# A change to a kernel

A Trainium2 kernel in Tile. Each change is traced through the code before it is run; then its result is given, and at the end why.

## The inputs

From the reference program:

~~~python
D_MODEL = 1024
BATCH = 1
SEQ = 1024
DEPTH = 1
DEC_BATCH = 8
DEC_SEQ = 8
PAST_LEN = 512
PAGE_SIZE = 128
HEAD_DIM = 64
D_MIX = D_MODEL
H_NSA = (D_MIX // 2) // HEAD_DIM
H_FOX = (D_MIX // 2) // HEAD_DIM
G_NSA = 2
R_NSA = H_NSA // G_NSA
CMP_LEN = 32
CMP_STRIDE = 16
CMP_HID = 2 * HEAD_DIM
SEL_BLOCK = 64
SEL_TOP = 16
WINDOW = 512
Q_BLOCK = 128
ROPE_THETA = 10000.0
EPS = 1e-6
NEG = -1e30
FORCED = 1e4
SIZES = [H_NSA * HEAD_DIM] + [G_NSA * HEAD_DIM] * 6 + [3 * H_NSA, H_NSA * HEAD_DIM] + [H_FOX * HEAD_DIM] * 3 + [H_FOX, H_FOX * HEAD_DIM]
SPLIT_POINTS = tuple(int(v) for v in np.cumsum(SIZES)[:-1])
N_IN = int(sum(SIZES))
kernel_name = 'nsa_fox_hymba_decode_step'
~~~

The reference program's inputs, by name, type and shape:

~~~text
x_prompt: float32 [1, 1024, 1024]
x_sample: float32 [8, 8, 1024]
cache_nsa_cmp_kv: float32 [1, 40, 128, 2, 2, 64]
cache_nsa_slc_kv: float32 [1, 40, 128, 2, 2, 64]
cache_nsa_win_kv: float32 [1, 8, 512, 2, 2, 64]
cache_fox_kv: float32 [1, 40, 128, 2, 8, 64]
cache_fox_logf: float32 [1, 40, 128, 8]
page_table: int32 [8, 4]
g_norm: float32 [1, 1024]
w_in: float32 [1, 1024, 3872]
b_f: float32 [1, 8]
gq_a: float32 [1, 64]
gk_cmp: float32 [1, 64]
gk_slc: float32 [1, 64]
gk_win: float32 [1, 64]
pe_cmp_k: float32 [1, 32, 64]
pe_cmp_v: float32 [1, 32, 64]
w_cmp1_k: float32 [1, 32, 64, 128]
w_cmp2_k: float32 [1, 128, 64]
w_cmp1_v: float32 [1, 32, 64, 128]
w_cmp2_v: float32 [1, 128, 64]
gq_b: float32 [1, 64]
gk_b: float32 [1, 64]
w_out: float32 [1, 1024, 1024]
~~~

## The kernel

This version passes the check below. Parts that the changes do not touch are left out, as marked.

~~~python
import math
from contextlib import ExitStack
import numpy as np
import concourse.bass as bass
import concourse.tile as tile
from concourse import mybir
from concourse.bass import ds
from concourse._compat import with_exitstack
F32 = mybir.dt.float32
F32R = mybir.dt.float32r
F16 = mybir.dt.float16
BF16 = mybir.dt.bfloat16
# ... lines 13 to 16 left out
PSUM = bass.MemoryType.PSUM
D = 1024
NT = 8
# ... lines 20 to 23 left out
NEG = -1e30
SHIFT = 5.5
TINY = 1e-30
def shape_constants():
    c = {}
    ident = np.eye(128, dtype=np.float32)
    tri = (np.arange(128)[:, None] <= np.arange(128)[None, :]).astype(np.float32)
    c["c_ident"] = ident
    c["c_tri"] = np.concatenate([tri, np.ones((128, 384), np.float32)], 1)
    dm = np.where(np.arange(128)[None, :] > np.arange(128)[:, None], NEG, 0).astype(np.float32)
    fm = np.where(np.arange(128)[None, :] < np.arange(128)[:, None], NEG, 0).astype(np.float32)
    c["c_mask"] = np.concatenate([dm, fm], 1)
    q = np.arange(T).reshape(NT, 128)
    st = np.where(np.arange(63)[None, None, :] * 16 + 31 <= q[:, :, None], 0, NEG).astype(np.float32)
    half = np.concatenate([st.reshape(T, 63).T, np.full((1, T), NEG, np.float32)], 0)
    c["c_stairt"] = np.concatenate([half, half], 0)
    st[:, :, 0] = 0
    st = np.concatenate([st, np.full((NT, 128, 1), NEG, np.float32)], 2)
    c["c_stair"] = np.ascontiguousarray(st.transpose(1, 0, 2))
# ... lines 43 to 70 left out
    c["c_rope"] = cs
    return c
def bc(ap, shape):
    return ap.to_broadcast(shape)
@with_exitstack
def layer_kernel(ctx, tc, a, o):
    nc = tc.nc
    P = ctx.enter_context(tc.tile_pool(name="const", bufs=1))
    SX = ctx.enter_context(ExitStack())
    SC = ctx.enter_context(ExitStack())
# ... lines 81 to 83 left out
    ident = P.tile([128, 128], F32, name="ident")
    ones = P.tile([128, 128], F32, name="ones")
# ... lines 86 to 88 left out
    nc.vector.memset(nhalf, -0.5)
    va16 = P.tile([128, NT, 4, 130], F16, name="va16")
    gate = P.tile([128, 9, 8, 3], F32, name="gate")
    fbx = P.tile([128, 9, 8], F32, name="fbx")
    logf = P.tile([128, 9, 8], F32, name="logf")
    gains = P.tile([128, 6, 64], F32, name="gains")
    bfb = P.tile([128, 8], F32, name="bfb")
    maskb = P.tile([128, 256], BF16, name="maskb")
    maskw = P.tile([128, 512], BF16, name="maskw")
    PJ = P
    identb = P.tile([128, 128], BF16, name="identb")
    vsc = P.tile([128, 4, 2], F32, name="vsc")
    zs = P.tile([128, 4], F32, name="zs")
    qs = P.tile([64, 2, 8, 64], F32, name="qs")
    nc.vector.memset(va16[:, :, :, 64:65], 1.0)
    ck_p = P.tile([63, 2, 64], F32, name="ck_p")
    cv_p = P.tile([63, 2, 65], F32, name="cv_p")
    nc.gpsimd.memset(cv_p[:, :, 64:65], 1.0)
    nc.vector.memset(fbx, 0.0)
    nc.vector.memset(gate, 0.0)
    X = SX.enter_context(tc.tile_pool(name="xt", bufs=1, side="right", reuse_waits="tile"))
    C = SC.enter_context(tc.tile_pool(name="cmp", bufs=1, reuse_waits="tile"))
    W = SX.enter_context(tc.tile_pool(name="w", bufs=2, side="right", reuse_waits="tile"))
    B = S1.enter_context(tc.tile_pool(name="work", bufs=2, side="right", reuse_waits="tile"))
    PS = S1.enter_context(tc.tile_pool(name="ps", bufs=1, space=PSUM))
    rope = B.tile([128, 9, 2, 32], F32, name="rope", bufs=1)
# ... lines 115 to 136 stand in the diff
        nc.gpsimd.tensor_tensor(st[:n, 0:1], st[:n, 1:2], nhalf[:n, 0:1], op=ALU.pow)
        nc.vector.scalar_tensor_tensor(sq[:n], x[:n], st[:n, 0:1], gb[:n], op0=ALU.mult, op1=ALU.mult)
        for h in range(2):
            p = PS.tile([128, 4, 128], F32, name="tr", bufs=2)
            for i in range(4):
                kt = 4 * h + i
                nc.tensor.transpose(p[:, i, :n], sq[:n, kt * 128:(kt + 1) * 128], ident[:n, :n])
            if t < NT:
                hi, lo = (z[:, 4 * h:4 * h + 4, t * 128:(t + 1) * 128] for z in (xth, xtl))
            else:
                hi, lo = (xts[:, 4 * h:4 * h + 4, z * 64:(z + 1) * 64] for z in (0, 1))
            nc.scalar.activation(hi, p[:, :, :n], AF.Copy)
            nc.vector.tensor_sub(lo, p[:, :, :n], hi)
    bank = {"tr": ("ctr", 1), "acc": ("acc", 4, 288), "ws": 2}
    w_in = a["w_in"][0].rearrange("(kt p) n -> p kt n", p=128)
    def load_w(cols, vcols=None, vi=None, split=None):
        n = sum(c1 - c0 for c0, c1 in cols)
        sv = W.tile([128, 24], F32, name="vst", bufs=3)
        un = W.tile([128, 4], F32, name="un", bufs=3)
        parts, st = [], []
        v0 = vcols.start if vcols is not None and vcols.start else n
        spans = [(slice(0, n), 0)] if vcols is None else [(vcols, 4)] + ([(slice(0, v0), 0)] if v0 < n else []) + (
            [(slice(vcols.stop, n), 8)] if vcols.stop < n else [])
        used = max(x for _, x in spans) + 4
        if vcols is not None and v0 == n:
            nc.gpsimd.memset(sv[:, 0:4], 0.0)
        for q in range(4):
# ... lines 164 to 168 left out
            sq = W.tile([128, 2, 288], F16, name="vsq", bufs=1)
            for c, x in spans:
                nc.scalar.activation(sq[:, :, c], s[:, :, c], AF.Square, accum_out=sv[:, x + q:x + q + 1])
            st.append(s)
        p = PS.tile([128, 12], F32, name="tr", bufs=bank["ws"])
        nc.tensor.matmul(p[:, 0:used], ones, sv[:, 0:used], start=True, stop=True)
# ... lines 175 to 179 left out
        for q in range(4):
            w = W.tile([128, 2, 2, 288], F16, name="wsp", bufs=8)
            hi, lo = (w[:, z, :, :n] for z in (0, 1))
            s = st[q][:, :, :n]
            if q % 2 if split is None else split:
# ... lines 185 to 195 left out
        if vcols is not None:
# ... lines 197 to 207 left out
    def project(w, n, t):
        ps = PS.tile([128, bank["acc"][2]], F32, name=bank["acc"][0], bufs=bank["acc"][1])
        if t < NT:
            for k in range(KT):
                for j, (x, i) in enumerate(((xth, 0), (xth, 1), (xtl, 0))):
# ... lines 213 to 216 left out
        lo = B.tile([64, 288], F32, name="slo", bufs=1)
        nc.scalar.activation(lo[:, :n], ps[64:128, :n], AF.Copy)
        s = B.tile([64, 288], F32, name="ssum", bufs=1)
# ... lines 220 to 223 left out
    def rms_scale(src, n, h, un):
        sq = B.tile([128, 4, 64], F32, name="nsq")
        ss = B.tile([128, 2, 4], F32, name="nss")
        nc.scalar.activation(sq[:n, :h], src, AF.Square)
        nc.vector.tensor_reduce(out=ss[:n, 0, :h], in_=sq[:n, :h], axis=AX.X, op=ALU.add)
# ... lines 229 to 231 left out
    def rotate(src, n, h, tab, t, dst):
        u = B.tile([128, 4, 64], F32, name="ropea")
        v = B.tile([128, 4, 64], F32, name="ropeb")
# ... lines 235 to 239 left out
    def norm_rotate(src, n, h, tab, t, dst, un):
        r = rms_scale(src, n, h, un)
        x = B.tile([128, 4, 64], F32, name="nx", bufs=1)
# ... lines 243 to 249 left out
    def rope_table(k, un):
        if k is None:
            r = B.tile([128, 9, 2, 64], F32, name="rt", bufs=1)
            for j in range(2):
                nc.gpsimd.tensor_scalar(r[:, :, 0, j * 32:(j + 1) * 32], rope[:, :, 0, :], un[:, 0:1], None, op0=ALU.mult)
            nc.vector.tensor_scalar(r[:, :, 1, 0:32], rope[:, :, 1, :], un[:, 0:1], -1.0, op0=ALU.mult, op1=ALU.mult)
            nc.gpsimd.tensor_scalar(r[:, :, 1, 32:64], rope[:, :, 1, :], un[:, 0:1], None, op0=ALU.mult)
            return r
        r = B.tile([128, 9, 2, 64], F32, name="rt", bufs=1)
        g1 = bc(gains[:, k, None, 0:32], [128, 9, 32])
        g2 = bc(gains[:, k, None, 32:64], [128, 9, 32])
        nc.vector.tensor_tensor(r[:, :, 0, 0:32], rope[:, :, 0, :], g1, op=ALU.mult)
        nc.vector.tensor_tensor(r[:, :, 0, 32:64], rope[:, :, 0, :], g2, op=ALU.mult)
        nc.vector.scalar_tensor_tensor(r[:, :, 1, 0:32], rope[:, :, 1, :], -1.0, g2, op0=ALU.mult, op1=ALU.mult)
        nc.vector.tensor_tensor(r[:, :, 1, 32:64], rope[:, :, 1, :], g1, op=ALU.mult)
# ... lines 265 to 280 left out
    def kv_tile(n):
        x = B.tile([128, 4, 64], F32, name="kv", bufs=3)
        return x
    def flat(ap):
        return ap.rearrange("p h d -> p (h d)")
    def do_cmp(ps, n, t, tab, un):
# ... lines 287 to 290 left out
        store("cmp", t, flat(kv[:n]), n)
    def do_kv(ps, n, t, tab, kind, i, un):
# ... lines 293 to 297 left out
        if t < NT:
            split_v(s[:, 2:4], va16[:, t, 2 * i:2 * i + 2], un)
            if kind == "slc":
                store("slc", t, flat(kv), n)
            elif t >= 4:
                nc.sync.dma_start(p_win[(t - 4) * 128:(t - 3) * 128], flat(kv))
            else:
                nc.sync.dma_start(kpark[t], flat(kd))
        elif kind == "slc":
            store("slc", t, flat(kv[:n]), n)
        else:
            nc.sync.dma_start(wpark, flat(kv[:n]))
            for b in range(NB):
                nc.sync.dma_start(s_win[b, 504:512], flat(kv[b * 8:b * 8 + 8]))
# ... lines 312 to 314 left out
    def do_qa(ps, n, t, tab, c, un):
        s = heads(ps[:n, 0:256], 4)
        if t < NT:
            q = kv_tile(n)
            norm_rotate(s, n, 4, tab, t, q[:], un)
            nc.sync.dma_start(qpark[t, :, 256 * c:256 * c + 256], flat(q))
        else:
            norm_rotate(s, n, 4, tab, t, qs[:, 0].rearrange("p (r g) d -> p g r d", g=2)[:, c], un)
    def do_kb(ps, n, t, c, un):
        dst = kv_tile(n)[:n]
        norm_gain(heads(ps[:n, 0:256], 4), n, 4, 4, dst, un)
        store("fox", t, flat(dst), n, 256 * c)
# ... lines 327 to 331 left out
    def do_vb(ps, n, t, c, un):
# ... lines 333 to 335 left out
        if t < NT:
            split_v(s, vb16[:, t, 4 * c:4 * c + 4], un)
        store("fox", t, flat(kv[:n]), n, 512 + 256 * c)
# ... lines 339 to 346 left out
    def do_z(ps, n, t, c, un):
# ... lines 348 to 350 left out
        th = B.tile([128, 256], F32, name="zt", tag="ropea")
        z = B.tile([128, 256], F32, name="z", tag="ropeb")
# ... lines 353 to 355 left out
    ptab = P.tile([1, 32], I32, name="ptab")
    page_regs = {}
    def page(b, j):
        if (b, j) not in page_regs:
            page_regs[b, j] = nc.sync.value_load(ptab[0:1, 4 * b + j:4 * b + j + 1], min_val=0,
                                                 max_val=a["cache_fox_kv"].shape[1] - 1)
        return page_regs[b, j]
    c_s = [C.tile([31, NB, 2, 64], F32, name=f"c_s{kv}") for kv in range(2)]
    cmp_pages = a["cache_nsa_cmp_kv"][0].rearrange("n (m p) s g d -> n m p (s g) d", p=2)
    cmp_prompt = o["p_cmp"][0, 0].rearrange("(a m p) s g d -> a m p (s g) d", a=4, p=2)
    cw2 = C.tile([128, 2, 64], F32, name="cw2")
    cbias = C.tile([128, 2, 2], F32, name="cbias")
    cw = []
    def cmp_weights():
        cw.append(C.tile([128, 2, 16, 128], F32, name="cw", tag="vb16"))
# ... lines 371 to 377 left out
    def cmp_hidden(acc, kv, n, dst):
        t = C.tile([128, 130], F32, name="hth", bufs=1)
        u = C.tile([128, 130], F32, name="hb", bufs=1)
# ... lines 381 to 383 left out
    def cmp_norm(src, n, h, dst):
        sq = C.tile([64, 4, 64], F32, name="csq", tag="ksp", bufs=1)
        ss = C.tile([64, 2, 4], F32, name="css")
        nc.scalar.activation(sq[:n, :h], src, AF.Square)
        nc.vector.tensor_reduce(out=ss[:n, 0, :h], in_=sq[:n, :h], axis=AX.X, op=ALU.add)
        nc.gpsimd.tensor_scalar(ss[:n, 1, :h], ss[:n, 0, :h], 1.0 / 64, EPS, op0=ALU.mult, op1=ALU.add)
        nc.gpsimd.tensor_tensor(ss[:n, 0, :h], ss[:n, 1, :h], nhalf[:n, :h], op=ALU.pow)
        for k in range(h):
            nc.vector.scalar_tensor_tensor(dst[:, k], src[:, k], ss[:n, 0, k:k + 1], gains[:n, 5, :],
                                           op0=ALU.mult, op1=ALU.mult)
    def cmp_pairs(loads, dst):
        st = []
        for load in loads:
            x = C.tile([128, 4, 2, 64], F32, name="cpair", bufs=4)
            load(x)
            st.append(x)
        for kv in range(2):
            p = PS.tile([128, 2, 2, 128], F32, name="ctr", bufs=1)
            for j in range(2):
                for g in range(2):
                    nc.tensor.transpose(p[:, j, g], st[j][:, 2 * kv + g].rearrange("m p d -> m (p d)"), ident)
            for g in range(2):
                nc.scalar.activation(dst(kv, g), p[:, :, g].rearrange("p j (c r) -> p r j c", r=8), AF.Copy)
    def cmp_acc(kv, n, view):
        acc = PS.tile([128, 256], F32, name="sa", bufs=1)
        for i in range(16):
            h, r = divmod(i, 8)
            nc.tensor.matmul(acc[:, 0:n], cw[0][:, kv, i], view(h, r), start=(i == 0), stop=(i == 15))
# ... lines 412 to 418 stand in the diff
            nc.sync.dma_start(pet[16 * kv:16 * kv + 16], (a["pe_cmp_k"], a["pe_cmp_v"])[kv][0].rearrange("(s p) d -> s (p d)", p=2))
        p = PS.tile([128, 2, 2, 128], F32, name="ctr", bufs=1)
        nc.tensor.transpose(p[:, 0, 0, 0:32], pet, ident[0:32, 0:32])
        for kv in range(2):
            nc.scalar.activation(cx[kv][:, :, 132:134],
                                 p[:, 0, 0, 16 * kv:16 * kv + 16].rearrange("p (h r) -> p r h", h=2), AF.Copy)
        def load(k):
            def f(x):
                for p in range(2):
                    nc.sync.dma_start(x[:, :, p], cmp_prompt[k, :, p])
            return f
        for q in range(2):
            cmp_pairs([load(2 * q), load(2 * q + 1)],
                      lambda kv, g: cx[kv][:, :, g * 66 + 32 * q:g * 66 + 32 * q + 32].rearrange("p r (j c) -> p r j c", j=2))
        for kv in range(2):
            acc = cmp_acc(kv, 133, lambda h, r: cx[kv][:, r, h:h + 133])
            nc.scalar.activation(cbias[:, kv, 0:1], acc[:, 132:133], AF.Copy)
            nc.scalar.activation(cbias[:, kv, 1:2], acc[:, 132:133], AF.Copy, scale=0.5)
            hs = C.tile([128, 130], F32, name="chs", tag="qsp", bufs=1)
            cmp_hidden(acc[:, 0:130], kv, 130, hs)
            p = PS.tile([128, 2, 2, 128], F32, name="ctr", bufs=1)
            pv_ = p[0:63, 0].rearrange("p a b -> p (a b)")[:, 0:128].rearrange("p (g d) -> p g d", g=2)
            for g in range(2):
                nc.tensor.matmul(pv_[:, g], hs[:, g * 66:g * 66 + 63], cw2[:, kv], start=True, stop=True)
            if kv == 0:
                cmp_norm(pv_, 63, 2, ck_p)
            else:
                nc.scalar.activation(cv_p[:, :, 0:64], pv_, AF.Copy)
    def cmp_cached(q):
        cy = [C.tile([128, 8, 4, 34], F32, name=f"cy{kv}", tag=f"cy{kv}") for kv in range(2)]
# ... lines 449 to 460 left out
        for kv in range(2):
            acc = cmp_acc(kv, 128, lambda h, r: cy[kv][:, r, :, h:h + 32])
            hs = C.tile([128, 130], F32, name="chs", tag="qsp", bufs=1)
            cmp_hidden(acc[:, 0:128], kv, 128, hs[:, 0:128])
            p = PS.tile([128, 2, 2, 128], F32, name="ctr", bufs=1)
# ... lines 466 to 476 left out
    def sample_compressed():
        qbn = C.tile([128, NB, 64], F32, name="qbn", tag="cpair", bufs=4)
        nc.gpsimd.memset(qbn, 0.0)
        p = PS.tile([128, 512], F32, name="ctr", bufs=1)
        pq = p[:, 0:256].rearrange("p (r b t) -> p r b t", r=4, b=8)
        for r in range(4):
            nc.tensor.transpose(p[:, r * 64:(r + 1) * 64], flat(qs[:, 0, 2 * r:2 * r + 2]), ident[0:64, 0:64])
# ... lines 484 to 487 left out
        kct = C.tile([128, NB, 32], F32, name="kct", tag="cpair", bufs=4)
        p = PS.tile([128, 512], F32, name="ctr", bufs=1)
        for b in range(NB):
            nc.tensor.transpose(p[:, b * 32:b * 32 + 31], flat(c_s[0][:, b]), ident[0:31, 0:31])
        pk = p[:, 0:256].rearrange("p (b n) -> p b n", b=NB)
        nc.scalar.activation(kct[:, :, 0:31], pk[:, :, 0:31], AF.Copy)
        p = PS.tile([128, 256], F32, name="sa", bufs=1)
# ... lines 495 to 497 left out
        cp = C.tile([64, NB, 32], F32, name="ccp", tag="cpair", bufs=4)
        cl = C.tile([64, 3, NB], F32, name="ccl", bufs=1)
# ... lines 500 to 505 left out
        p = PS.tile([128, 512], F32, name="ctr", bufs=1)
        for b in range(NB):
            nc.tensor.transpose(p[0:31, b * 64:(b + 1) * 64], cp[:, b, 0:31], ident[0:64, 0:64])
        cpt = C.tile([31, NB, 64], F32, name="ccpt", tag="cy0")
        nc.scalar.activation(cpt.rearrange("p b r -> p (b r)"), p[0:31], AF.Copy)
        oc = C.tile([64, NB, 64], F32, name="coc", tag="cy1")
        for q in range(4):
            p = PS.tile([128, 256], F32, name="sa", bufs=1)
# ... lines 514 to 519 left out
        p = PS.tile([128, 512], F32, name="ctr", bufs=1)
        for b in range(NB):
            nc.tensor.transpose(p[0:64, b * 64:(b + 1) * 64], oc[:, b], ident[0:64, 0:64])
        o0 = C.tile([64, 8, 64], F32, name="o0", tag="cpair", bufs=4)
        nc.scalar.activation(o0.rearrange("d h (b t) -> d b h t", b=NB),
                             p[0:64].rearrange("d (b h t) -> d b h t", b=NB, h=8), AF.Copy)
        nc.sync.dma_start(otpark, o0)
    def finish_gates():
        nc.vector.tensor_scalar(gate, gate, 1.0, 0.5, op0=ALU.add, op1=ALU.mult)
        for k in range(2):
            gk = gate[:, 0:NT, :, 1 + k]
            nc.vector.tensor_scalar(gk, gk, vsc[:, k, 1:2], None, op0=ALU.mult)
        lw = B.tile([128, 5, 72], F32, name="lw", tag="rt", bufs=1)
        x = fbx.rearrange("p t h -> p (t h)")
        nc.vector.scalar_tensor_tensor(lw[:, 0], x, -1.0, x, op0=ALU.mult, op1=ALU.max)
        nc.scalar.activation(lw[:, 1], lw[:, 0], AF.Exp, scale=-1.0)
        nc.vector.tensor_scalar(lw[:, 2], lw[:, 1], 2.0, None, op0=ALU.add)
        nc.vector.reciprocal(lw[:, 2], lw[:, 2])
        nc.vector.tensor_tensor(lw[:, 1], lw[:, 1], lw[:, 2], op=ALU.mult)
        nc.vector.tensor_tensor(lw[:, 2], lw[:, 1], lw[:, 1], op=ALU.mult)
        nc.vector.tensor_scalar(lw[:, 3], lw[:, 2], 1.0 / 17, None, op0=ALU.mult)
        for k in (15, 13, 11, 9, 7, 5, 3):
            nc.vector.scalar_tensor_tensor(lw[:, 3], lw[:, 3], 1.0 / k, lw[:, 2], op0=ALU.add, op1=ALU.mult)
        nc.vector.scalar_tensor_tensor(lw[:, 3], lw[:, 3], 1.0, lw[:, 1], op0=ALU.add, op1=ALU.mult)
        nc.vector.tensor_scalar(lw[:, 4], x, 0.0, None, op0=ALU.min)
        nc.vector.scalar_tensor_tensor(logf.rearrange("p t h -> p (t h)"), lw[:, 3], -2.0, lw[:, 4],
                                       op0=ALU.mult, op1=ALU.add)
        nc.sync.dma_start(o["p_logf"][0, 0].rearrange("(t p) h -> p t h", p=128), logf[:, 0:8])
        nc.sync.dma_start(o["s_logf"][0].rearrange("b t h -> (b t) h"), logf[0:64, 8])
    cpark = nc.dram_tensor("cpark", (2, 8, T), F32).ap()
    km, qm, k1, q1 = [], [], [], []
# ... lines 551 to 559 stand in the diff
        pc = PS.tile([128, NT, 8], F32, name="ctr", bufs=1)
        nc.tensor.matmul(pc, tri, logf[:, 0:NT], start=True, stop=False)
        for j in range(NT - 1):
            nc.tensor.matmul(pc[:, j + 1:], ones, bc(logf[:, j:j + 1], [128, NT - 1 - j, 8]),
                             start=False, stop=(j == NT - 2))
        nch = C.tile([128, NT, 16], F32R, name="nch")
        nc.scalar.activation(nch[:, :, 0:8], pc, AF.Copy, scale=-1.0)
        nc.vector.scalar_tensor_tensor(nch[:, :, 8:16], pc, -1.0, f32(nch[:, :, 0:8]), op0=ALU.mult, op1=ALU.subtract)
        for h in range(2):
            p = PS.tile([128, 512], F32, name="ctr", bufs=1)
            for t in range(4):
                nc.tensor.transpose(p[0:16, t * 128:(t + 1) * 128], f32(nch[:, 4 * h + t]), ident)
            cdec = C.tile([16, 512], F32R, name="cdec", tag="ksp", bufs=1)
            nc.scalar.activation(cdec, p[0:16], AF.Copy)
            nc.sync.dma_start(cpark.rearrange("x h t -> (x h) t")[:, 512 * h:512 * h + 512], f32(cdec))
    lp = P.tile([128, 4, NB, 8], F32, name="slp")
    def load_logf():
        logf_pages = a["cache_fox_logf"][0]
        for b in range(NB):
            for j in range(4):
                nc.sync.dma_start(lp[:, j, b], logf_pages[ds(page(b, j), 1)].rearrange("o t h -> (o t) h"))
    def fox_first():
        fox_operands(C, ("c_s0", "c_s1", "cy0", "cy1"))
        fox_load(0)
        fox_prep(0)
    def split_heads(src, hi, lo):
        nc.scalar.activation(hi, src, AF.Copy)
        nc.gpsimd.tensor_sub(lo, src, f32(hi))
    def transposed(sc):
        p = PS.tile([128, 4, 128], F32, name=bank["tr"][0], bufs=bank["tr"][1])
        for t in range(4):
            nc.tensor.transpose(p[:, t], f32(sc[:, t]), ident)
# ... lines 592 to 594 left out
    def fox_load(h):
        kq[h] = kq[h + 1] = r = []
        for src in (kfox[:, :, 0], qbpark):
            for j in range(2):
                x = C.tile([128, 4, 2, 64], F32, name="kql", tag="cpair", bufs=4)
                nc.sync.dma_start(x, src[:, 4 * j:4 * j + 4, h:h + 2])
                r.append(x)
    def fox_prep(h):
        i = h % 2
        nc.sync.dma_start(f32(km[i][64:66]), cpark[:, h])
        for j in range(2):
            c = slice(512 * j, 512 * j + 512)
            ks = C.tile([128, 4, 128], F32R, name="ksp", bufs=1)
            split_heads(kq[h][j][:, :, h % 2], ks[:, :, 0:64], ks[:, :, 64:128])
            nc.scalar.activation(k1[i][:, c], transposed(ks), AF.Copy)
            qsp = C.tile([128, 4, 128], F32R, name="qsp", bufs=1)
            split_heads(kq[h][2 + j][:, :, h % 2], qsp[:, :, 64:128], qsp[:, :, 0:64])
            nc.vector.tensor_copy(q1[i][:, c], transposed(qsp))
        nc.sync.dma_start(f32(km[i][0:64]), f32(k1[i][0:64]))
        nc.sync.dma_start(f32(qm[i][0:64]), f32(q1[i][64:128]))
# ... lines 615 to 625 left out
    def pv(po, hi, lo, blocks, v, first, last):
        for x, (b, s) in enumerate(blocks):
            c = slice(b * 128, b * 128 + 128)
# ... lines 629 to 633 left out
    def put_max(m, rows, q, cols):
        n, k = m.shape[1], m.shape[1] // 4
        p = PM.tile([128, 128], F32, name=bank["smax"][0], bufs=bank["smax"][1])
        nc.tensor.transpose(p[0:n], m, ident)
# ... lines 638 to 642 left out
    def causal_max(s, m0, m):
        junk = PJ.tile([128, 512], BF16, name="junk", bufs=1)
        n = s.shape[1]
        nc.vector.tensor_tensor_reduce(out=junk[:, :n], in0=s, in1=maskw[:, 512 - n:512], scale=1.0, scalar=m0,
                                       op0=ALU.add, op1=ALU.max, accum_out=m)
    def fox_max(h, c):
# ... lines 649 to 651 left out
        for x in range(4):
            t = 4 * c + x
            for s in range(c + 1):
# ... lines 655 to 657 left out
                nc.tensor.matmul(p[:, :n], qm[i][0:66, t * 128:(t + 1) * 128], km[i][0:66, k0 * 128:k0 * 128 + n],
# ... lines 659 to 662 left out
                    nc.vector.tensor_reduce(out=mst[:, s, x:x + 1], in_=p[:, :n], axis=AX.X, op=ALU.max)
        put_max(m, 96, qm[i], slice(512 * c, 512 * c + 512))
    def fox_attend(h, c):
        i = h % 2
        po = PM.tile([128, 4, 65], F32, name="pv", bufs=bank["pv"][1])
        last = 4 * c + 3
        for j in range(last + 1):
            x0 = max(0, j - 4 * c)
            cols = slice(512 * c + 128 * x0, 512 * c + 512)
            n = 512 - 128 * x0
            ps = PM.tile([128, 512], F32, name="st", bufs=2)
            nc.tensor.matmul(ps[:, :n], km[i][0:97, j * 128:(j + 1) * 128], qm[i][0:97, cols], start=True, stop=False)
            nc.tensor.matmul(ps[:, :n], k1[i][:, j * 128:(j + 1) * 128], q1[i][:, cols], start=False, stop=j < 4 * c)
            if j >= 4 * c:
                nc.tensor.matmul(ps[:, 0:128], identb, maskb[:, 128:256], start=False, stop=True)
            hi, lo = exp_split(ps, 128, n)
            pv(po, hi, lo, [(x - x0, x) for x in range(x0, 4)], vb16[:, j, h], j == 0, j == last)
            fill(rate)
        l = B2.tile([128, 2, 4], F32, name="l")
        nc.vector.reciprocal(l[:, 1], po[:, :, 64])
        nc.vector.tensor_scalar(l[:, 0], l[:, 1], vsc[:, 2 + h // 4, 1:2], None, op0=ALU.mult)
        if i == 0:
            obt[c] = B2.tile([128, 4, 2, 64], F32, name="obt")
        nc.vector.tensor_tensor(obt[c][:, :, i], po[:, :, 0:64], bc(l[:, 0, :, None], [128, 4, 64]), op=ALU.mult)
        if i:
# ... lines 688 to 697 stand in the diff
    chunks += [("kb", [(2328, 2584)], 0), ("kb", [(2584, 2840)], 1)]
    chunks += [("qb", [(1816, 2072)], 0), ("qb", [(2072, 2328)], 1)]
    chunks += [("vb", [(2840, 3096)], 0), ("vb", [(3096, 3352)], 1)]
    chunks += [("z", [(1304, 1560)], 0), ("z", [(1560, 1816)], 1), ("z", [(3360, 3616)], 2), ("z", [(3616, 3872)], 3)]
    tabs = {"cmp": None, "slc": 1, "win": 2, "qa": 0}
    background = {1: [cmp_weights, cmp_prompt_tokens], 2: [lambda: cmp_cached(0)], 3: [lambda: cmp_cached(1)],
                  4: [lambda: cmp_cached(2)], 5: [lambda: cmp_cached(3)], 6: [sample_compressed],
                  7: [setup_masks, finish_gates], 8: [fox_decay, load_logf], 9: [fox_first]}
    win_rows = a["cache_nsa_win_kv"][0].rearrange("b t s g d -> b t (s g d)")
    def load_chunk(ci):
        kind, cols, c = chunks[ci]
        vi = {"slc": 0, "win": 1, "vb": 2 + c}.get(kind)
        return load_w(cols, None if vi is None else slice(128, 256) if vi < 2 else slice(0, 256), vi,
                      True if kind == "z" else None)
    def project_chunk(ci, tab, wn):
        kind, cols, c = chunks[ci]
        w, n, un = wn
        if kind in tabs and c == 0:
            tab[:] = [rope_table(tabs[kind], un)]
        for t in range(9):
# ... lines 718 to 723 stand in the diff
                do_cmp(ps, r, t, tab[0], un)
            elif kind in ("slc", "win"):
                do_kv(ps, r, t, tab[0], kind, 0 if kind == "slc" else 1, un)
                if kind == "win":
                    do_gates(ps, r, t, un)
            elif kind == "qa":
                do_qa(ps, r, t, tab[0], c, un)
            elif kind == "kb":
                do_kb(ps, r, t, c, un)
            elif kind == "qb":
                do_qb(ps, r, t, c, un)
            elif kind == "vb":
                do_vb(ps, r, t, c, un)
            else:
# ... lines 738 to 751 stand in the diff
        nc.tensor.matmul(p[:, 0:8], ones, g8[:, 1], start=True, stop=True)
# ... lines 753 to 770 stand in the diff
            nc.vector.tensor_scalar(gains[:, i, :], gains[:, i, :], 0.125, None, op0=ALU.mult)
    tab = []
    first_loads()
    x_tile(0)
    setup()
    loaded = load_chunk(0)
    for ci in range(11):
        if ci == 9:
            vb16 = C.tile([128, NT, 8, 130], F16, name="vb16", tag="vb16")
            nc.vector.memset(vb16[:, :, :, 64:65], 1.0)
        w = loaded
        for t in project_chunk(ci, tab, w):
            if t == 1:
                loaded = load_chunk(ci + 1)
            if t == 3:
                for f in background.get(ci, ()):
                    f()
    S1.close()
    PM = ctx.enter_context(tc.tile_pool(name="psm", bufs=1, space=PSUM, reuse_waits="tile"))
    SP = ctx.enter_context(ExitStack())
    PS = SP.enter_context(tc.tile_pool(name="ps2", bufs=1, space=PSUM, reuse_waits="tile"))
    bank.update({"smax": ("smax", 2), "tr": ("tr", 1), "acc": ("acc", 2, 512), "pv": ("pv", 1), "ws": 1})
    C2 = SC.enter_context(tc.tile_pool(name="fxc", bufs=1, reuse_waits="tile"))
    B2 = SC.enter_context(tc.tile_pool(name="fxw", bufs=2, reuse_waits="tile"))
    S2 = ctx.enter_context(ExitStack())
    B = S2.enter_context(tc.tile_pool(name="work2", bufs=2, side="right", reuse_waits="tile"))
    BE = B2
    fox_operands(C2, ("km1", "qm1", "k11", "q11"))
    def rest():
        w = loaded
        for ci in range(11, 15):
            n = None
            for t in project_chunk(ci, tab, w):
                if t == 1 and ci < 14:
                    n = load_chunk(ci + 1)
# ... lines 806 to 837 left out
    PS = ctx.enter_context(tc.tile_pool(name="ps3", bufs=1, space=PSUM, reuse_waits="tile"))
    SMAX, PV, CTR = 2, 1, 3
# ... lines 840 to 867 left out
    def nsa_keys(t):
        ks = B2.tile([128, 4, 128], F32R, name="nks", bufs=1)
        kn = B2.tile([128, 4, 64], F32, name="kn")
        nc.sync.dma_start(flat(kn[:, 0:2]), outs["slc"][0][t * 128:(t + 1) * 128, 0:128])
        nc.sync.dma_start(flat(kn[:, 2:4]), p_win[(t - 4) * 128:(t - 3) * 128, 0:128] if t >= 4 else kpark[t])
        split_heads(kn, ks[:, :, 0:64], ks[:, :, 64:128])
        p = turned(t)
        for i in range(4):
            nc.tensor.transpose(p[:, i * 128:(i + 1) * 128], f32(ks[:, i]), ident)
        pk = p.rearrange("p (i n) -> p i n", i=4)
        c = slice(t * 128, (t + 1) * 128)
        nc.scalar.activation(k1a[:, :, c], pk, AF.Copy)
        nc.sync.dma_start(f32(kma[0:64, :, c]), f32(k1a[0:64, :, c]))
    def nsa_queries(t):
# ... lines 882 to 886 left out
        for g in range(2):
            p = turned(t)
            for i in range(4):
                nc.tensor.transpose(p[:, i * 128:(i + 1) * 128], f32(qsp[:, 4 * g + i]), ident)
            q1 = B2.tile([128, 512], F32R, name="nq1", bufs=4)
            qm = B2.tile([128, 512], F32R, name="nqm", bufs=4)
            nc.gpsimd.memset(qm[64:67].bitcast(F32), 0.0)
            nc.scalar.activation(q1, p, AF.Copy)
            nc.sync.dma_start(f32(qm[0:64]), f32(q1[64:128]))
            r.append((q1, qm))
        return r
    def nsa_max(g, t, qm):
        m = B2.tile([128, 3, 4], F32, name="nm")
        m2 = B2.tile([128, 2, 4], F32, name="nm2")
        for k in range(2):
# ... lines 902 to 905 left out
            for s, (j0, j1) in enumerate(parts):
                n = (j1 - j0) * 128
                c = 512 // n
                for r0 in range(0, 4, c):
# ... lines 910 to 912 left out
                    masks = [(slice(n - 128, n), 0)] if diag and c > 1 else []
                    masks += [(slice(0, 128), 128)] if k == 1 and j0 == t - 4 else []
                    for r in range(c):
                        nc.tensor.matmul(pr[:, r], qm[0:67, (r0 + r) * 128:(r0 + r + 1) * 128],
                                         kma[0:67, 2 * k + g, j0 * 128:j1 * 128], start=r == 0,
                                         stop=not masks and r == c - 1, skip_group_check=True)
                    for x, (z, b) in enumerate(masks):
                        nc.tensor.matmul(pr[:, :, z], identb, bc(maskb[:, None, b:b + 128], [128, c, 128]), start=False,
# ... lines 921 to 927 left out
        for r in range(4):
            nc.tensor.matmul(pr[:, r], qm[0:67, r * 128:(r + 1) * 128], kmc[0:67, g, 64 * g:64 * g + 64],
                             start=r == 0, stop=False, skip_group_check=True)
        nc.tensor.matmul(pr, identb, bc(stair[:, t:t + 1], [128, 4, 64]), start=False, stop=True, skip_group_check=True)
        nc.vector.tensor_reduce(out=m[:, 2], in_=pr, axis=AX.X, op=ALU.max)
        put_max(m.rearrange("p k r -> p (k r)"), 64, qm, slice(0, 512))
# ... lines 934 to 945 left out
    def nsa_attend(g, t, q1, qm, oa):
        for k in range(2):
            lo = 0 if k == 0 else max(0, t - 4)
            po = PM.tile([128, 4, 65], F32, name="pv", bufs=PV)
            for j0 in range(lo, t + 1, 2):
# ... lines 951 to 953 left out
                for x, j in enumerate(js):
                    c = slice(j * 128, (j + 1) * 128)
                    diag, far = j == t, k == 1 and j == t - 4
                    ps = PM.tile([128, 512], F32, name="st", bufs=2)
                    nc.tensor.matmul(ps, kma[0:67, 2 * k + g, c], qm[0:67], start=True, stop=False)
                    nc.tensor.matmul(ps, k1a[:, 2 * k + g, c], q1, start=False, stop=not (diag or far))
                    if diag or far:
                        mk = maskb[:, 128:256] if diag else maskb[:, 0:128]
                        nc.tensor.matmul(ps, identb, bc(mk[:, None, :], [128, 4, 128]), start=False, stop=True)
# ... lines 963 to 966 left out
                for x, j in enumerate(js):
                    s = slice(512 * x, 512 * x + 512)
# ... lines 969 to 971 left out
    def nsa_compressed(t, qq, oa):
        pc = B3.tile([128, 512], F32, name="pc", bufs=1)
        ps = PM.tile([128, 512], F32, name="st", bufs=2)
        for g in range(2):
            q1, qm = qq[g]
            nc.tensor.matmul(ps, kmc[0:67, g], qm[0:67], start=g == 0, stop=False)
            nc.tensor.matmul(ps, k1c[:, g], q1, start=False, stop=False)
        nc.tensor.matmul(ps, identb, bc(stairt[:, None, t * 128:(t + 1) * 128], [128, 4, 128]), start=False, stop=True)
# ... lines 980 to 1001 left out
    for g in range(2):
        nc.tensor.transpose(p[:, g * 64:(g + 1) * 64], f32(csp[:, g]), ident[0:64, 0:64])
    for g in range(2):
        z = slice(64 * g, 64 * g + 64)
# ... lines 1006 to 1012 left out
    B5 = S5.enter_context(tc.tile_pool(name="sfw", bufs=2, side="right", reuse_waits="tile"))
# ... lines 1014 to 1029 left out
    for new, c in ((knew, 0), (vnew, 1)):
        nc.sync.dma_start(flat(new[0:64, 0:2]), outs["slc"][1][:, 128 * c:128 * c + 128])
        nc.sync.dma_start(flat(new[0:64, 2:4]), wpark[:, 128 * c:128 * c + 128])
        nc.sync.dma_start(flat(new[0:64, 4:12]), outs["fox"][1][:, 512 * c:512 * c + 512])
    nc.gpsimd.memset(qf, 0.0)
    p = PS.tile([128, 512], F32, name="ctr", bufs=CTR)
    for x in range(6):
        nc.tensor.transpose(p[:, x * 64:(x + 1) * 64], flat(knew[:, 2 * x:2 * x + 2]), ident[0:64, 0:64])
    nc.scalar.activation(ktn.rearrange("p x t -> p (x t)"), p[:, 0:384], AF.Copy)
    p = PS.tile([128, 512], F32, name="ctr", bufs=CTR)
    for x in range(4):
        nc.tensor.transpose(p[:, x * 64:(x + 1) * 64], flat(qs[:, 1, 2 * x:2 * x + 2]), ident[0:64, 0:64])
    for q in range(2):
        z = slice(64 * q, 64 * q + 64)
        nc.scalar.activation(qf[z, :, :, 8 * q:8 * q + 8].rearrange("p b c t -> p c b t"),
                             p[z, 0:256].rearrange("p (c b t) -> p c b t", c=4, b=NB), AF.Copy)
    def sample_decay():
        nc.gpsimd.dma_start(spread.rearrange("p b r -> p (b r)"), a["c_spread"])
        st = B5.tile([128, 512], F32, name="sst", tag="skt", bufs=2)
        nc.sync.dma_start(st, a["c_tri"])
# ... lines 1050 to 1053 left out
        p = PS.tile([128, 512], F32, name="ctr", bufs=CTR)
        for j in range(4):
            nc.tensor.matmul(p[0:64, 128 * j:], lp[:, j].rearrange("p b h -> p (b h)"), st[:, 0:512 - 128 * j],
                             start=(j == 0), stop=(j == 3))
        p2 = PS.tile([128, 512], F32, name="ctr", bufs=CTR)
        for j in range(4):
            nc.tensor.matmul(p2[0:64, 0:64], lp[:, j].rearrange("p b h -> p (b h)"), ones[:, 0:64], start=(j == 0), stop=False)
        nc.tensor.matmul(p2[0:64, 0:64], l8.rearrange("p b h -> p (b h)"), st[0:64, 0:64], start=False, stop=True)
        for q, c in ((p[0:64], slice(0, 512)), (p2[0:64, 0:64], slice(512, 576))):
# ... lines 1063 to 1065 left out
    def sample_bank():
        early[1] += 1
        if early[0] and early[1] % 5 in (1, 3):
            return PM.tile([128, 512], F32, name="st", bufs=2)
        return PS.tile([128, 512], F32, name="ctr", bufs=CTR)
    def softmax_rows(s, e):
        st = B5.tile([128, 8], F32, name="sms")
        nc.vector.tensor_reduce(out=st[:, 0:1], in_=s, axis=AX.X, op=ALU.max)
        nc.vector.tensor_reduce(out=st[:, 1:2], in_=e, axis=AX.X, op=ALU.max)
        nc.vector.tensor_scalar(st[:, 2:3], st[:, 0:1], st[:, 1:2], -1.0, op0=ALU.max, op1=ALU.mult)
        pr = B5.tile([128, 640], F32, name="spr")
        nc.gpsimd.memset(pr[:, 576:640], 0.0)
        nc.scalar.activation(pr[:, 0:512], s, AF.Exp, bias=st[:, 2:3], accum_out=st[:, 3:4])
        nc.scalar.activation(pr[:, 512:576], e, AF.Exp, bias=st[:, 2:3], accum_out=st[:, 4:5])
        nc.vector.tensor_tensor(st[:, 6:7], st[:, 3:4], st[:, 4:5], op=ALU.add)
        nc.vector.reciprocal(st[:, 7:8], st[:, 6:7])
        return pr, st[:, 7:8]
    def probs_t(pr):
        pt = B5.tile([128, 5, 128], F32, name="spt")
        p = sample_bank()
        for j in range(4):
            nc.tensor.transpose(p[:, j * 128:(j + 1) * 128], pr[:, j * 128:(j + 1) * 128], ident)
        nc.scalar.activation(pt[:, 0:4].rearrange("p j r -> p (j r)"), p, AF.Copy)
        p = sample_bank()
        nc.tensor.transpose(p[:, 0:128], pr[:, 512:640], ident)
        nc.vector.tensor_copy(pt[:, 4], p[:, 0:128])
        return pt
    def sample_nsa(b):
# ... lines 1094 to 1099 left out
        for x in (sl, wi):
            p = sample_bank()
            for j in range(4):
                nc.tensor.transpose(p[:, j * 128:(j + 1) * 128], x[:, j, 0:128], ident)
# ... lines 1104 to 1107 left out
        r = [slice(64 * x, 64 * x + 64) for x in range(2)]
# ... lines 1109 to 1111 left out
        nc.tensor.matmul(s[r[1], 0:8], identb[:, 64:128], cnew[:, 512:520], start=False, stop=True, skip_group_check=True)
        p = sample_bank()
        for x in range(2):
            nc.tensor.matmul(p[r[x], 0:64], identb[:, r[x]], cnew[:, 64 * b:64 * b + 64], start=True, stop=False,
# ... lines 1116 to 1119 left out
    def sample_nsa_out(b, pages, pr, rl):
        r = [slice(64 * x, 64 * x + 64) for x in range(2)]
# ... lines 1122 to 1126 left out
        for j in range(5):
            for x, pg in enumerate(pages):
# ... lines 1129 to 1131 left out
                else:
                    nc.tensor.matmul(po[r[x], 0:128], pt[:, 4, r[x]], flat(vnew[:, 2 * x:2 * x + 2]), start=False,
                                     stop=True, skip_group_check=True)
        on = B5.tile([128, 64], F32, name="son")
        for q in range(4):
            z = slice(32 * q, 32 * q + 32)
            nc.scalar.activation(on[z], po[z, (q % 2) * 64:(q % 2) * 64 + 64], AF.Copy, scale=rl[z])
        p = sample_bank()
        nc.tensor.transpose(p[0:64, 0:128], on, ident)
# ... lines 1141 to 1143 left out
    def sample_fox(b):
# ... lines 1145 to 1155 left out
        for c in range(4):
            p = sample_bank()
            for j in range(4):
                nc.tensor.transpose(p[:, j * 128:(j + 1) * 128], k[j][:, c * 128:(c + 1) * 128], ident)
            nc.scalar.activation(kt[:, c], p, AF.Copy)
        yield
        r = [slice(32 * c, 32 * c + 32) for c in range(4)]
# ... lines 1163 to 1166 left out
        nc.tensor.matmul(p[:, 0:64], identb, cnew[:, 64 * b:64 * b + 64], start=False, stop=False, skip_group_check=True)
# ... lines 1168 to 1172 left out
    def sample_fox_out(b, v, pr, rl):
        r = [slice(32 * c, 32 * c + 32) for c in range(4)]
# ... lines 1175 to 1193 left out
        nc.tensor.transpose(p[0:64, 0:128], on, ident)
# ... lines 1195 to 1198 left out
    def sample_step(b, scores, finish):
# ... lines 1200 to 1202 left out
        live = [*pending, *([run()] if scores is not None else [])]
        while live:
            for g in live[:]:
                if next(g, live) is live:
# ... lines 1207 to 1209 left out
        pending[:] = [finish(b, *r)] if scores is not None else []
# ... lines 1211 to 1246 left out
    for k in range(4):
# ... lines 1248 to 1250 left out
        p = PS.tile([128, 512], F32, name="ctr", bufs=CTR)
        for h in range(8):
            nc.tensor.transpose(p[0:64, h * 64:(h + 1) * 64], ot[k][:, h], ident[0:64, 0:64])
# ... lines 1254 to 1264 left out
    B6 = ctx.enter_context(tc.tile_pool(name="outw", bufs=1, side="right", reuse_waits="tile"))
    w_out = a["w_out"][0].rearrange("(kt p) n -> p kt n", p=128)
    woh = W3.tile([128, KT, D], F32R, name="woh")
    wol = W3.tile([128, KT, D], F32R, name="wol")
    def load_wout(k):
        for h in range(2):
            c = slice(512 * h, 512 * h + 512)
            st = B6.tile([128, 512], F32, name="wos", bufs=2)
            nc.sync.dma_start(st, w_out[:, k, c])
            nc.scalar.activation(woh[:, k, c], st, AF.Copy)
            nc.gpsimd.tensor_sub(wol[:, k, c], st, f32(woh[:, k, c]))
    def project_out(t, oa):
        n = 128 if t < NT else 64
        z = B6.tile([128, D], F32, name="z", bufs=1)
# ... lines 1279 to 1282 left out
        else:
            oa, obl = os_[:, 0], flat(os_[:, 1])
        u = z
        oa = flat(oa)
        for i in range(4):
            c = slice(256 * i, 256 * i + 256)
# ... lines 1289 to 1294 left out
        for h in range(2):
            p = PS.tile([128, 4, 128], F32, name="ctr", bufs=CTR)
            for i in range(4):
                k = 4 * h + i
                nc.tensor.transpose(p[:, i, :n], u[:n, k * 128:(k + 1) * 128], ident[:n, :n])
            s = slice(4 * h, 4 * h + 4)
            nc.scalar.activation(uh[:, s, :n], p[:, :, :n], AF.Copy)
            nc.vector.tensor_sub(ul[:, s, :n], p[:, :, :n], f32(uh[:, s, :n]))
        x = B6.tile([128, D], F32, name="xr", bufs=1)
        nc.sync.dma_start(x[:n], xp[t * 128:(t + 1) * 128] if t < NT else xs_flat)
        for h in range(2):
            c = slice(512 * h, 512 * h + 512)
            ps = PS.tile([128, 512], F32, name="ctr", bufs=CTR)
            if t == NT:
                sample_product(ps, uh, lambda i, k: (woh, wol)[i][:, k, c])
            else:
                for k in range(KT):
                    for j, (l, w) in enumerate(((uh, woh), (uh, wol), (ul, woh))):
# ... lines 1313 to 1320 left out
    def out_part(t, ks, src, z, uh, ul):
# ... lines 1322 to 1324 left out
        for i in range(0, m, 2):
            c = slice(128 * i, 128 * i + 256)
            nc.vector.scalar_tensor_tensor(u[:, c], src[:, c], zs[:n, (ks.start + i) // 2:(ks.start + i) // 2 + 1], u[:, c],
                                           op0=ALU.mult, op1=ALU.mult)
        p = PS.tile([128, 4, 128], F32, name="ctr", bufs=CTR)
        for i in range(m):
            nc.tensor.transpose(p[:, i, :n], u[:, i * 128:(i + 1) * 128], ident[:n, :n])
        nc.scalar.activation(uh[:, ks, :n], p[:, 0:m, :n], AF.Copy)
        nc.vector.tensor_sub(ul[:, ks, :n], p[:, 0:m, :n], f32(uh[:, ks, :n]))
    def project_last(t, oa):
        n = 128 if t < NT else 64
        z = B6.tile([128, D], F32, name="z", bufs=1)
        nc.sync.dma_start(z[:n], zpark[t, :n])
        x = B6.tile([128, D], F32, name="xr", bufs=1)
        nc.sync.dma_start(x[:n], xp[t * 128:(t + 1) * 128] if t < NT else xs_flat)
        if t < NT:
            obl = B6.tile([128, 512], F32, name="obl", bufs=1)
            nc.sync.dma_start(obl, obpark[t].rearrange("p h d -> p (h d)"))
            nsa, fox = flat(oa), obl
        else:
            nsa, fox = flat(os_[:, 0]), flat(os_[:, 1])
# ... lines 1346 to 1349 left out
        ps = [PS.tile([128, 512], F32, name="ctr", bufs=CTR) for _ in range(2)]
        for ks, src in ((slice(4, 8), fox), (slice(0, 2), nsa[:, 0:256]), (slice(2, 4), nsa[:, 256:512])):
            out_part(t, ks, src, z, uh, ul)
            for h in range(2):
                c = slice(512 * h, 512 * h + 512)
                terms = ((uh, woh), (uh, wol)) if t == NT else ((uh, woh), (uh, wol), (ul, woh))
                for k in range(ks.start, ks.stop):
                    for j, (l, w) in enumerate(terms):
# ... lines 1358 to 1360 left out
        for h in range(2):
            c = slice(512 * h, 512 * h + 512)
# ... lines 1363 to 1388 left out
_INS = ['x_prompt', 'x_sample', 'cache_nsa_cmp_kv', 'cache_nsa_slc_kv', 'cache_nsa_win_kv', 'cache_fox_kv',
        'cache_fox_logf', 'page_table', 'g_norm', 'w_in', 'b_f', 'gq_a', 'gk_cmp', 'gk_slc', 'gk_win',
        'pe_cmp_k', 'pe_cmp_v', 'w_cmp1_k', 'w_cmp2_k', 'w_cmp1_v', 'w_cmp2_v', 'gq_b', 'gk_b', 'w_out']
# ... lines 1392 to 1397 left out
def kernel(**inputs):
# ... lines 1399 to 1410 left out
    for i, (name, shape) in enumerate(_OUTS):
# ... lines 1412 to 1416 left out
~~~

## The check

Each version is built for the chip and then run in the instruction-level simulator with its race detector on. The run must end, and the outputs must be finite and agree with the reference within bounds. A version can fail by a data race, a semaphore race, a deadlock, NaN or inf, wrong values, a read of memory that it has not written, or a refusal by the build. The simulator fills memory that was never written with NaN and refuses most reads of bytes that still belong to an earlier tile. Tile gives a tile its slot at its first write; tiles of one tag take their slots in the order in which the code first writes them, while other ready work may be reordered; a deadlock over slots is found when the kernel is built.

## Change 1, to the kernel above

~~~diff
--- before.py
+++ after.py
@@ -115,22 +115,20 @@
     xth = X.tile([128, KT, T], F16, name="xth")
     xtl = X.tile([128, KT, T], F16, name="xtl")
     xts = X.tile([128, KT, 128], F16, name="xts")
-    xbuf = C.tile([128, 4, D], F32, name="xbuf", tag="vb16")
     gb = C.tile([128, D], F32, name="gb", tag="cy0")
-    sqx = C.tile([128, D], F32, name="sqx", tag="cy1")
     gmax = X.tile([128, 4], F32, name="gmax")
     g8 = X.tile([128, 2, 8], F32, name="g8")
-    grow = C.tile([1, D + 392], F32, name="grow")
+    grow = C.tile([1, 392], F32, name="grow")
     xs_flat = a["x_sample"].rearrange("b t d -> (b t) d")
     xp = a["x_prompt"][0]
     def load_x(t):
         n = 128 if t < NT else 64
-        x = xbuf[:, t % 3]
+        x = B.tile([128, D], F32, name="xin", bufs=5)
         nc.sync.dma_start(x[:n], xp[t * 128:(t + 1) * 128] if t < NT else xs_flat)
         return x, n
     def x_tile(t):
         x, n = load_x(t)
-        sq = sqx if t % 2 else xbuf[:, 3]
+        sq = B.tile([128, D], F32, name="xsq")
         st = B.tile([128, 2], F32, name="xst")
         nc.scalar.activation(sq[:n], x[:n], AF.Square, accum_out=st[:n, 0:1])
         nc.gpsimd.tensor_scalar(st[:n, 1:2], st[:n, 0:1], gmax[:n, 0:1], gmax[:n, 3:4], op0=ALU.mult, op1=ALU.add)
@@ -412,7 +410,7 @@
         return acc
     def cmp_prompt_tokens():
         cx = [C.tile([128, 8, 134], F32, name=f"cx{kv}", tag=f"cy{kv}") for kv in range(2)]
-        pet = C.tile([32, 128], F32, name="cpe", tag="ksp", bufs=1)
+        pet = C.tile([32, 128], F32, name="cpe", tag="grow")
         for kv in range(2):
             nc.gpsimd.memset(cx[kv][:, :, 64:66], 0.0)
             nc.gpsimd.memset(cx[kv][:, :, 130:132], 0.0)
@@ -551,9 +549,10 @@
     def fox_operands(pool, tags):
         for r, n, tag in zip((km, qm, k1, q1), ("km", "qm", "k1", "q1"), tags):
             r.append(pool.tile([128, T], F32R, name=f"{n}{len(r)}", tag=tag))
-        nc.gpsimd.memset(km[-1][64:96].bitcast(F32), 0.0)
-        nc.gpsimd.memset(km[-1][96:128].bitcast(F32), 1.0)
-        nc.gpsimd.memset(qm[-1][64:96].bitcast(F32), 1.0)
+        e = nc.gpsimd if pool is C else nc.vector
+        e.memset(km[-1][64:96].bitcast(F32), 0.0)
+        e.memset(km[-1][96:128].bitcast(F32), 1.0)
+        e.memset(qm[-1][64:96].bitcast(F32), 1.0)
     def fox_decay():
         tri = C.tile([128, 128], F32, name="tri")
         nc.sync.dma_start(tri, a["c_tri"][:, 0:128])
@@ -688,10 +687,12 @@
             nc.sync.dma_start(obpark[4 * c:4 * c + 4, :, h - 1:h + 1].rearrange("t p h d -> p t (h d)"),
                               obt[c].rearrange("p t h d -> p t (h d)"))
     def setup_masks():
-        nc.gpsimd.dma_start(maskb, a["c_mask"])
-        nc.gpsimd.memset(maskw[:, 0:384], 0.0)
-        nc.gpsimd.dma_start(maskw[:, 384:512], a["c_mask"][:, 0:128])
-        nc.gpsimd.dma_start(identb, a["c_ident"])
+        st = B.tile([128, 4, 64], F32, name="ropea")
+        nc.sync.dma_start(flat(st), a["c_mask"])
+        nc.scalar.activation(maskb, flat(st), AF.Copy)
+        nc.vector.memset(maskw[:, 0:384], 0.0)
+        nc.scalar.activation(maskw[:, 384:512], flat(st[:, 0:2]), AF.Copy)
+        nc.scalar.activation(identb, ident, AF.Copy)
     chunks = [("cmp", [(512, 768)], 0)]
     chunks += [("slc", [(768, 1024)], 0), ("win", [(1024, 1304), (3352, 3360)], 0)]
     chunks += [("qa", [(0, 256)], 0), ("qa", [(256, 512)], 1)]
@@ -718,6 +719,8 @@
             if ci == 0 and t < 8:
                 x_tile(t + 1)
                 if t == 2:
+                    setup_loads()
+                if t == 4:
                     setup_rows()
             ps, r = project(w, n, t)
             if kind == "cmp":
@@ -738,14 +741,9 @@
                 do_z(ps, r, t, c, un)
             yield t
     def first_loads():
-        nc.scalar.dma_start(grow[:, 0:D], a["g_norm"])
         nc.scalar.dma_start(g8[:, 0], a["g_norm"][0].rearrange("(p k) -> p k", k=8))
+        nc.scalar.dma_start(gb, a["g_norm"].to_broadcast([128, D]))
         nc.scalar.dma_start(ident, a["c_ident"])
-        for i, n in enumerate(("gq_a", "gk_slc", "gk_win", "gq_b", "gk_b", "gk_cmp")):
-            nc.gpsimd.dma_start(grow[:, D + 64 * i:D + 64 * i + 64], a[n])
-        nc.gpsimd.dma_start(grow[:, D + 384:D + 392], a["b_f"])
-        nc.gpsimd.dma_start(rope, a["c_rope"])
-        nc.gpsimd.dma_start(ptab, a["page_table"].rearrange("(one b) j -> one (b j)", one=1))
         nc.vector.memset(ones, 1.0)
         nc.vector.tensor_tensor(g8[:, 1], g8[:, 0], g8[:, 0], op=ALU.mult)
         p = PS.tile([128, 512], F32, name="tr", bufs=2)
@@ -753,18 +751,19 @@
         nc.vector.tensor_reduce(out=gmax[:, 1:2], in_=p[:, 0:8], axis=AX.X, op=ALU.add)
         nc.vector.tensor_scalar(gmax[:, 0:1], gmax[:, 1:2], 2.0 ** -30, 1e-30, op0=ALU.mult, op1=ALU.max)
         nc.vector.tensor_scalar(gmax[:, 3:4], gmax[:, 0:1], D * EPS, None, op0=ALU.mult)
-        for h in range(2):
-            c = slice(512 * h, 512 * h + 512)
-            p = PS.tile([128, 512], F32, name="tr", bufs=2)
-            nc.tensor.matmul(p, ones[0:1], grow[:, c], start=True, stop=True)
-            nc.vector.tensor_copy(gb[:, c], p)
     def setup():
         nc.gpsimd.tensor_scalar(gmax[:, 2:3], gmax[:, 0:1], float(D), None, op0=ALU.mult)
         nc.gpsimd.tensor_tensor(gmax[:, 2:3], gmax[:, 2:3], nhalf[:, 0:1], op=ALU.pow)
         nc.vector.reciprocal(gmax[:, 2:3], gmax[:, 2:3])
+    def setup_loads():
+        nc.sync.dma_start(rope, a["c_rope"])
+        for i, n in enumerate(("gq_a", "gk_slc", "gk_win", "gq_b", "gk_b", "gk_cmp")):
+            nc.sync.dma_start(grow[:, 64 * i:64 * i + 64], a[n])
+        nc.sync.dma_start(grow[:, 384:392], a["b_f"])
+        nc.sync.dma_start(ptab, a["page_table"].rearrange("(one b) j -> one (b j)", one=1))
     def setup_rows():
         p = PS.tile([128, 512], F32, name="tr", bufs=2)
-        nc.tensor.matmul(p[:, 0:392], ones[0:1], grow[:, D:D + 392], start=True, stop=True)
+        nc.tensor.matmul(p[:, 0:392], ones[0:1], grow[:, 0:392], start=True, stop=True)
         nc.scalar.activation(gains.rearrange("p i d -> p (i d)"), p[:, 0:384], AF.Copy)
         nc.vector.tensor_copy(bfb, p[:, 384:392])
         for i in (0, 3):
~~~

### Trace

**Step 1. The hunks, in order.**
- Hunk 115: `xbuf` (tag vb16), `sqx` (tag cy1) go. `xin` (B, 5 slots) and `xsq` (B, 2 slots) replace them. `grow` shrinks from `[1, D + 392]` to `[1, 392]`.
- Hunk 412: `pet` moves from tag ksp to tag grow.
- Hunk 551: the memsets in `fox_operands` go to Vector for pools other than C.
- Hunk 688: `setup_masks` loads fp32 through a `ropea` tile and casts on Scalar. `identb` comes from `ident`.
- Hunk 718: `setup_loads()` is called at t == 2 of chunk 0. `setup_rows()` moves from t == 2 to t == 4.
- Hunks 738 and 753: `first_loads` loses the loads of `grow`, `rope` and `ptab`. `gb` is filled by one broadcast DMA. `setup_loads` takes over the removed loads of the gains, `b_f`, `rope` and `ptab`, and `setup_rows` indexes `grow[:, 0:392]`.

**Step 2. Space for `xin` and `xsq`.**
B gains 5 × 4096 + 2 × 4096 = 28672 bytes per partition. C loses 4096 from `grow`. The vb16 slot is still held up by `cw` (2·16·128·4 = 16384) and `vb16` (8·8·130·2 = 16640). The cy1 slot is held up by `cy1` (8·4·34·4 = 4352).

The printed tiles come to about 21.5 KB in P, 35 KB in X, 50 KB in C and 48 KB in B. W has 18432 for `wsp` plus its other tiles. The staging tile of W is in lines 164 to 168, which are left out. At 2304 bytes a slot, even eight slots would bring the sum to roughly 193 KB, against the 208 KiB (212992 bytes) that the Trainium skill's SBUF page gives as usable. Other hidden temporaries are unseen, so the total is not exact, but nothing printed shows an overflow.

**Step 3. Rotation of `xin` and `xsq`.**
`x_tile(0)` writes xin slot 0, `x_tile(1)` slot 1, `x_tile(4)` slot 4, `x_tile(5)` slot 0 again, and `x_tile(8)` slot 3. Could slot 0 stay blocked? The readers of tile 0 are the Square and the `scalar_tensor_tensor` in the same call. Both precede the write of tile 5 and depend on nothing after it.

`xsq` alternates between two slots. Tile 2 needs the transposes of tile 0, which feed `xth` and `xtl`. For t = 8 only 64 rows are written and `[:n]` reads the same 64. There is no cycle and no unwritten row.

**Step 4. `gb`.**
`nc.scalar.dma_start(gb, a["g_norm"].to_broadcast([128, D]))` writes all 128 partitions before `x_tile(0)` reads `gb[:n]`. A DMA source may repeat, by the DMA page, and each destination element is named once. The dtype is F32 on both sides, so no cast is asked of a hardware queue. The last read is in `x_tile(8)`, at t = 7 of chunk 0. The cy0 slot then passes to `cx0` in chunk 1. This closes.

**Step 5. `pet` in the grow slot.**
`pet` is `[32, 128]` F32, 512 bytes per partition, against 1568. `grow` is last read by the matmul of `setup_rows` at t == 4 of chunk 0. `pet` is first written at t == 3 of chunk 1. Both halves, rows 0 to 15 and 16 to 31, are loaded before the transpose.

**Step 6. The gains and bias path.**
`setup_loads` writes `grow` columns 0 to 383 in six pieces and 384 to 391 from `b_f`. `setup_rows` reads 0:392 two trips later, so program order is write, then read. `gains` is first needed by `rope_table(1, un)` in chunk 1, and `bfb` serves the gates of chunk 2. The body of `do_cmp` (lines 287 to 290) is left out, but chunk 0's table has k None and takes no gain. `ptab` is read by `page`, whose first visible calls belong to background work from chunk 2 on, later than t == 2 of chunk 0.

**Step 7. `rope`.**
The only writer in the new code is `nc.sync.dma_start(rope, a["c_rope"])` in `setup_loads`. Who reads it first?

The main loop starts with ci = 0, and `chunks[0]` is `("cmp", [(512, 768)], 0)`. On the first `next`, `project_chunk` evaluates `if kind in tabs and c == 0`. `tabs` holds "cmp" with value None, and c is 0, so `tab[:] = [rope_table(tabs[kind], un)]` runs before `for t in range(9)`.

With k None, `rope_table` emits four instructions. The first is `nc.gpsimd.tensor_scalar(r[:, :, 0, j * 32:(j + 1) * 32], rope[:, :, 0, :], un[:, 0:1], ...)` for j = 0, and the others also read `rope[:, :, 0, :]` or `rope[:, :, 1, :]`.

Then t = 0 runs `x_tile(1)` and a projection, t = 1 runs `x_tile(2)` and a projection, and only t = 2 reaches `setup_loads()`. Calls before the loop are `first_loads`, `x_tile(0)`, `setup()` and `load_chunk(0)`. The first no longer contains the rope load, the second and third do not name rope, and the printed part of `load_w` has no business with it.

**Step 8. Can scheduling rescue the read?**
The dependency is recorded in the order the code is traced. The read comes first, so the later DMA becomes a write after a read, held behind the four table instructions. It cannot supply them. The tile also has its slot assigned at first write, and no write precedes this read. The bytes read are unwritten NaN, or the access has no valid owner. The table `r` of chunk 0 is used by `do_cmp` for every t through `tab[0]` and is not rebuilt after t = 2, so any surviving run would carry NaN into the compressed keys too.

**Step 9. Remaining places.**
In `setup_masks`, the `ropea` tile is 256 fp32 wide. `flat(st)` is `[128, 256]`, matching `c_mask`, and `flat(st[:, 0:2])` is the first 128 columns, matching the old source. The Scalar copies write bf16 into SBUF, which is legal.

In `fox_operands`, the Vector memsets cover partitions 64–95, 96–127 and 64–95 through an F32 bitcast of the same ranges as before. Tile's tracking covers the new engine.

**Step 10. Weighing.**
The rope read in step 7 happens on every schedule, before the `rope` load. It is the earliest fault, ahead of any NaN in an output. A build complaint about the same unwritten tile is the main alternative form. The forecast is a read of memory never written.

Verdict before the run: it reads memory that it has not written, or goes out of bounds (chance of passing: 4 in 100).

### Result

The version read memory that it had not written, or went out of bounds.

~~~text
RuntimeError: Attempt to read data for sbuf tensor rope_97 (id: 24) accessed memory that's uninitialized
~~~

## Trying a fix

Step 7 found this fault: `rope_97` is the tile `rope`, which `rope_table(None, un)` reads before trip t == 2 reaches `setup_loads`. The repair must load it before chunk 0's table; `setup()` does so, behind the first `x_tile` load.

~~~diff
--- before.py
+++ after.py
@@ -753,9 +753,9 @@
         nc.vector.tensor_scalar(gmax[:, 3:4], gmax[:, 0:1], D * EPS, None, op0=ALU.mult)
     def setup():
+        nc.sync.dma_start(rope, a["c_rope"])
         nc.gpsimd.tensor_scalar(gmax[:, 2:3], gmax[:, 0:1], float(D), None, op0=ALU.mult)
         nc.gpsimd.tensor_tensor(gmax[:, 2:3], gmax[:, 2:3], nhalf[:, 0:1], op=ALU.pow)
         nc.vector.reciprocal(gmax[:, 2:3], gmax[:, 2:3])
     def setup_loads():
-        nc.sync.dma_start(rope, a["c_rope"])
         for i, n in enumerate(("gq_a", "gk_slc", "gk_win", "gq_b", "gk_b", "gk_cmp")):
             nc.sync.dma_start(grow[:, 64 * i:64 * i + 64], a[n])
~~~

`setup()` runs before `project_chunk` starts, so the table reads depend on the `rope` load. No tile is added and the sync queue keeps the transfer. The other moved loads still precede their printed readers: `gains` in chunk 1, `bfb` in chunk 2, `ptab` in later background work. The remaining risk is a second fault that the first one hid, in the new `xin` rotation, the shared grow slot or a left-out reader; a pass is likely. Chance of passing: 88 in 100.

The patched version passed the check.

The run confirms the cure: the `rope` load now precedes the table's reads in traced order, and no check is loosened. The patched version was not run on a chip. Only that load leaves `setup_loads`, so its place at `t == 2` is given up, but it stays on `nc.sync`. The other moved loads and new tiles passed only together, so no hunk is proven alone. The printed code shows no other fault. The try counts `bfb` among the printed readers, but the body of `do_gates` is left out, so its use in chunk 2 is inferred.

## Why change 1 failed

The deciding rule is Tile's: dependencies follow the order in which the code is traced, so a load traced after the reads counts as a write after them and cannot feed them. Before the change the `rope` load stood in `first_loads`, ahead of the loop, which protected the table's reads.

A chip would be harmed too: the table would be built from whatever bytes the slot held, and `tab[0]` goes to `do_cmp` in every trip of chunk 0 (not run).

The trace in hindsight. The forecast was right. Step 7 decided it: it set the call of `rope_table` ahead of the loop against `setup_loads()` at `t == 2`, and checked the calls before the loop. Step 8 rightly ruled out a rescue by reordering. The space sum of step 2 assumed the staging tile in left-out lines, and the NaN reaching the compressed keys in step 8 rests on the unprinted body of `do_cmp`. The patched version keeps the `xin`/`xsq` tiles, the `gb` broadcast, `pet` in the grow slot and the new `setup_masks`, so its pass settles the doubts about space and slots for the build and the simulator.

To carry over. When a load is moved later in the traced order, find the tile's first reader in call order, including code that runs before the loop's first trip, such as a table built on entry.
